# Key transposes to token-major DRAM moved later onto a fourth job queue, with the query-length row tile cleared first

A Trainium2 kernel in Tile, reviewed for correctness before it was run.

## The reference

~~~python
import math
import jax, jax.numpy as jnp
from jax import lax
import numpy as np
D_MODEL = 1024
BATCH = 1
SEQ = 1024
DEPTH = 2
N_META = 16
CHUNK = 64
N_PAD = (-N_META) % CHUNK
DN_HEADS = 4
DN_HEAD_DIM = 128
DN_WIDTH = DN_HEADS * DN_HEAD_DIM
SC_GROUPS = 4
SC_WIDTH = D_MODEL - DN_WIDTH
MIX_WIDTH = DN_WIDTH + SC_WIDTH
DN_CONV = 3
SC_CONV = 3
D_FF = ((-(-8 * D_MODEL // 3) + 255) // 256) * 256
RMS_EPS = 1e-6
L2_EPS = 1e-6
IN_SIZES = (3 * DN_WIDTH, DN_WIDTH, 2 * DN_HEADS, 2 * DN_HEADS, SC_WIDTH, SC_WIDTH, SC_WIDTH)
IN_WIDTH = 4 * DN_WIDTH + 4 * DN_HEADS + 3 * SC_WIDTH
kernel_name = "hymba_gdn_shortconv_encoder"
def rmsnorm(x, w):
    xf = x.astype(jnp.float32)
    y = xf * lax.rsqrt(jnp.mean(xf * xf, axis=-1, keepdims=True) + RMS_EPS)
    return (y * w.astype(jnp.float32)).astype(x.dtype)
def l2norm(x):
    xf = x.astype(jnp.float32)
    return xf * lax.rsqrt(jnp.sum(xf * xf, axis=-1, keepdims=True) + L2_EPS)
def depthwise_conv_centred(x, w):
    K, C = w.shape
    return lax.conv_general_dilated(
        x, w.astype(x.dtype)[:, None, :], window_strides=(1,),
        padding=[(K // 2, K // 2)], dimension_numbers=('NWC', 'WIO', 'NWC'),
        feature_group_count=C)
def chunk_gated_delta_rule(q, k, v, g, beta):
    Bsz, T, H, Dk = q.shape
    Dv = v.shape[-1]
    N = T // CHUNK
    def to_chunks(t):
        return jnp.swapaxes(t.reshape((Bsz, N, CHUNK) + t.shape[2:]), 2, 3)
    q = to_chunks(q) * (Dk ** -0.5)
    k = to_chunks(k)
    v = to_chunks(v)
    g = to_chunks(g)
    beta = to_chunks(beta)
    G = jnp.cumsum(g, axis=-1)
    incl = jnp.tril(jnp.ones((CHUNK, CHUNK), dtype=bool))
    strict = jnp.tril(jnp.ones((CHUNK, CHUNK), dtype=bool), -1)
    decay_mat = jnp.exp(jnp.where(incl, G[..., :, None] - G[..., None, :], -jnp.inf))
    kb = k * beta[..., None]
    vb = v * beta[..., None]
    M = jnp.where(strict, jnp.einsum('bnhid,bnhjd->bnhij', kb, k) * decay_mat, 0.0)
    A = M + jnp.eye(CHUNK, dtype=M.dtype)
    u = lax.linalg.triangular_solve(A, vb, left_side=True, lower=True, unit_diagonal=True)
    w = lax.linalg.triangular_solve(A, kb * jnp.exp(G)[..., None], left_side=True, lower=True,
                                    unit_diagonal=True)
    attn = jnp.einsum('bnhid,bnhjd->bnhij', q, k) * decay_mat
    q_dec = q * jnp.exp(G)[..., None]
    k_dec = k * jnp.exp(G[..., -1:] - G)[..., None]
    g_last = jnp.exp(G[..., -1])
    def step(S, inp):
        u_c, w_c, qd_c, kd_c, a_c, gl_c = inp
        v_new = u_c - jnp.einsum('bhcd,bhde->bhce', w_c, S)
        o = jnp.einsum('bhcd,bhde->bhce', qd_c, S) + jnp.einsum('bhij,bhje->bhie', a_c, v_new)
        S = S * gl_c[..., None, None] + jnp.einsum('bhcd,bhce->bhde', kd_c, v_new)
        return S, o
    S0 = jnp.zeros((Bsz, H, Dk, Dv), jnp.float32)
    xs = tuple(jnp.moveaxis(t, 1, 0) for t in (u, w, q_dec, k_dec, attn, g_last))
    _, o = lax.scan(step, S0, xs)
    o = jnp.transpose(o, (1, 0, 3, 2, 4))
    return o.reshape(Bsz, T, H, Dv)
def hybrid_mixer(h, w_in, conv_qkv_w, a_log, dt_bias, dn_norm_w, sc_conv_w, w_out):
    Bsz, L, _ = h.shape
    proj = h @ w_in.astype(h.dtype)
    idx = list(np.cumsum(IN_SIZES)[:-1])
    qkv, z, b_raw, a_raw, sc_b, sc_c, sc_h = jnp.split(proj, idx, axis=-1)
    qkv = jax.nn.silu(depthwise_conv_centred(qkv, conv_qkv_w))
    q, k, v = jnp.split(qkv, 3, axis=-1)
    q = l2norm(q.reshape(Bsz, L, DN_HEADS, DN_HEAD_DIM))
    k = l2norm(k.reshape(Bsz, L, DN_HEADS, DN_HEAD_DIM))
    v = v.reshape(Bsz, L, DN_HEADS, DN_HEAD_DIM).astype(jnp.float32)
    beta = jax.nn.sigmoid(b_raw.astype(jnp.float32)).reshape(Bsz, L, 2, DN_HEADS)
    g = -jnp.exp(a_log.astype(jnp.float32)) * jax.nn.softplus(
        a_raw.astype(jnp.float32).reshape(Bsz, L, 2, DN_HEADS) + dt_bias.astype(jnp.float32))
    def lpad(t):
        return jnp.pad(t, ((0, 0), (N_PAD, 0)) + ((0, 0),) * (t.ndim - 2))
    def flip(t):
        return jnp.flip(t, axis=1)
    qp, kp, vp, gp, bp = lpad(q), lpad(k), lpad(v), lpad(g), lpad(beta)
    o_fwd = chunk_gated_delta_rule(qp, kp, vp, gp[:, :, 0], bp[:, :, 0])
    o_bwd = flip(chunk_gated_delta_rule(flip(qp), flip(kp), flip(vp),
                                        flip(gp[:, :, 1]), flip(bp[:, :, 1])))
    o = (o_fwd + o_bwd)[:, N_PAD:]
    o = o * lax.rsqrt(jnp.mean(o * o, axis=-1, keepdims=True) + RMS_EPS)
    zf = z.astype(jnp.float32).reshape(Bsz, L, DN_HEADS, DN_HEAD_DIM)
    o = (o * dn_norm_w.astype(jnp.float32) * jax.nn.silu(zf)).reshape(Bsz, L, DN_WIDTH)
    o = o.astype(h.dtype)
    y_sc = sc_b * depthwise_conv_centred(sc_c * sc_h, sc_conv_w)
    mix = jnp.concatenate([o, y_sc], axis=-1)
    return mix @ w_out.astype(h.dtype)
def swiglu(h, w_gate_up, w_down):
    gate, up = jnp.split(h @ w_gate_up.astype(h.dtype), 2, axis=-1)
    return (jax.nn.silu(gate) * up) @ w_down.astype(h.dtype)
def setup_inputs(seed: int = 0) -> dict:
    key = jax.random.key(seed)
    ks = jax.random.split(key, 16)
    f32 = jnp.float32
    x = jax.random.normal(ks[0], (BATCH, SEQ, D_MODEL), f32)
    meta_tokens = jax.random.normal(ks[1], (N_META, D_MODEL), f32)
    norm1_w = 1.0 + 0.01 * jax.random.normal(ks[2], (DEPTH, D_MODEL), f32)
    w_in = jax.random.normal(ks[3], (DEPTH, D_MODEL, IN_WIDTH), f32) * D_MODEL ** -0.5
    conv_qkv_w = jax.random.normal(ks[4], (DEPTH, DN_CONV, 3 * DN_WIDTH), f32) * DN_CONV ** -0.5
    a_log = jnp.log(jax.random.uniform(ks[5], (DEPTH, 2, DN_HEADS), f32, minval=1.0, maxval=16.0))
    dt = jnp.exp(jax.random.uniform(ks[6], (DEPTH, 2, DN_HEADS), f32,
                                    minval=math.log(1e-3), maxval=math.log(1e-1)))
    dt_bias = dt + jnp.log(-jnp.expm1(-dt))
    dn_norm_w = 1.0 + 0.01 * jax.random.normal(ks[7], (DEPTH, DN_HEAD_DIM), f32)
    sc_conv_w = jax.random.normal(ks[8], (DEPTH, SC_CONV, SC_WIDTH), f32) * SC_CONV ** -0.5
    w_out = jax.random.normal(ks[9], (DEPTH, MIX_WIDTH, D_MODEL), f32) * MIX_WIDTH ** -0.5
    norm2_w = 1.0 + 0.01 * jax.random.normal(ks[10], (DEPTH, D_MODEL), f32)
    w_gate_up = jax.random.normal(ks[11], (DEPTH, D_MODEL, 2 * D_FF), f32) * D_MODEL ** -0.5
    w_down = jax.random.normal(ks[12], (DEPTH, D_FF, D_MODEL), f32) * D_FF ** -0.5
    final_norm_w = 1.0 + 0.01 * jax.random.normal(ks[13], (D_MODEL,), f32)
    return {"x": x, "meta_tokens": meta_tokens, "norm1_w": norm1_w, "w_in": w_in,
            "conv_qkv_w": conv_qkv_w, "a_log": a_log, "dt_bias": dt_bias,
            "dn_norm_w": dn_norm_w, "sc_conv_w": sc_conv_w, "w_out": w_out,
            "norm2_w": norm2_w, "w_gate_up": w_gate_up, "w_down": w_down,
            "final_norm_w": final_norm_w}
def reference(x, meta_tokens, norm1_w, w_in, conv_qkv_w, a_log, dt_bias, dn_norm_w,
              sc_conv_w, w_out, norm2_w, w_gate_up, w_down, final_norm_w):
    Bsz = x.shape[0]
    meta = jnp.broadcast_to(meta_tokens.astype(x.dtype)[None], (Bsz, N_META, D_MODEL))
    h = jnp.concatenate([meta, x], axis=1)
    for l in range(DEPTH):
        h = h + hybrid_mixer(rmsnorm(h, norm1_w[l]), w_in[l], conv_qkv_w[l], a_log[l],
                             dt_bias[l], dn_norm_w[l], sc_conv_w[l], w_out[l])
        h = h + swiglu(rmsnorm(h, norm2_w[l]), w_gate_up[l], w_down[l])
    h = rmsnorm(h, final_norm_w)
    return h[:, N_META:]
_drawn_inputs = setup_inputs
def setup_inputs(seed=0):
    import zlib
    import numpy as np
    out = dict(_drawn_inputs(seed))
    spreads = {}
    factors = {'meta_tokens': 2.865,
     'norm1_w': 3.116,
     'dn_norm_w': 8.0,
     'norm2_w': 6.153,
     'final_norm_w': 5.486}
    for name, (base, spread) in spreads.items():
        noise = np.random.default_rng([zlib.crc32(name.encode()), seed]).standard_normal(out[name].shape)
        drawn = base * np.exp(spread * noise) if base else spread * noise
        out[name] = __import__('jax').numpy.asarray(drawn.astype(out[name].dtype))
    for name, factor in factors.items():
        out[name] = (out[name] * factor).astype(out[name].dtype)
    return out
~~~

## The kernel before

This version passed the check below.

Parts that the change does not touch are left out, as marked.

~~~python
from contextlib import ExitStack
import concourse.bass as bass
import concourse.tile as tile
from concourse import mybir
from concourse._compat import with_exitstack
F32 = mybir.dt.float32
F32R = mybir.dt.float32r
BF16 = mybir.dt.bfloat16
AF = mybir.ActivationFunctionType
ALU = mybir.AluOpType
DEPTH = 2
D = 1024
KT = 8
NMETA = 16
L = 1040
H = 4
HD = 128
FT = 22
EPS = 1e-6
WK = 4
BIG = 1e30
C_ID, C_UT, C_LT, C_NF, C_NB, C_SEL, C_SEL2, C_MISC = 0, 128, 256, 384, 512, 640, 656, 672
C_W = 673
P_L = 65
P_N1, P_N2, P_CV, P_SC, P_DN = 0, 8, 16, 52, 64
P_W = 2 * P_L + 8
FULL = [(0, 348), (348, 694), (694, 1040)]
TAIL = [(16, 528), (528, 1040)]
LATE = [(14, 356), (356, 698), (698, 1040)]
NP = FT // 2
BLOCKS = (3, 3, 3, 2)
@with_exitstack
def trunk(ctx: ExitStack, tc: tile.TileContext, xT, w_in, w_ba, w_out, w_gu, w_dn,
          par_d, alog_d, dtb_d, cst_d, eye_d, out):
    nc = tc.nc
    sb = ctx.enter_context(tc.tile_pool(name="sb", bufs=1))
    wp = ctx.enter_context(tc.tile_pool(name="wp", bufs=3))
    dram = ctx.enter_context(tc.tile_pool(name="dram", bufs=1, space=bass.MemoryType.DRAM))
    psp = ctx.enter_context(tc.tile_pool(name="psp", bufs=2, space=bass.MemoryType.PSUM))
# ... lines 40 to 43 left out
    def big(tag, dt=F32):
        return sb.tile([128, 4, L], dt, tag=tag, name=nm(tag))
    def row(tag, dt=F32, bufs=1):
        return sb.tile([128, L], dt, tag=tag, bufs=bufs, name=nm(tag))
    def t2k(tag):
        return sb.tile([128, 4, 128], F32, tag="ck2", bufs=5, name=nm(tag))
    def c4k(tag="c"):
        return sb.tile([128, L], F32, tag="c", bufs=2, name=nm(tag))
    def bank(tag):
        return psp.tile([128, 512], F32, tag=tag, bufs={"acc": 3, "a": 1, "f": 2, "b": 2}[tag], name=nm("p" + tag))
# ... lines 54 to 65 left out
    def after(ins, prev):
        if prev is not None:
            tc.add_manual_dep(ins.ins, prev.ins.name, dep, reason="order")
# ... lines 69 to 72 left out
    act = nc.scalar.activation
    tt = nc.vector.tensor_tensor
    stt = nc.vector.scalar_tensor_tensor
    ts = nc.vector.tensor_scalar
    ptt = nc.gpsimd.tensor_tensor
    dma = nc.sync.dma_start
    adma = nc.scalar.dma_start
    qdma = nc.gpsimd.dma_start
    par = sb.tile([128, P_W], F32, name="par")
    dma(par, par_d)
    ones = sb.tile([128, 128], F32, name="ones")
    nc.vector.memset(ones, 1.0)
    epsc = sb.tile([128, 1], F32, name="epsc")
    act(out=epsc, in_=ones[:, 0:1], func=AF.Copy, scale=EPS)
    spin = bank("a")
    [mm(spin[:, 0:128], ones, ones, start=True, stop=True) for _ in range(13)]
    mmp = [None]
    evp = [None]
    jobs, jobs2, jobs3 = [], [], []
    lastw = [None, None]
    def wsplit(src, hi, lo, raw=None):
        kk = src.shape[1]
        if raw is None:
            raw = wp.tile([128, WK, 128], F32, tag="raw", bufs=2, name=nm("raw"))
        dma(raw[:, 0:kk, :], src)
        lastw[0] = act(out=hi, in_=raw[:, 0:kk, :], func=AF.Copy)
        lastw[1] = tt(out=lo, in0=raw[:, 0:kk, :], in1=hi.bitcast(F32), op=ALU.subtract)
    def wload(src, nk):
        res = []
        step = min(nk, WK)
        for k0 in range(0, nk, step):
            kk = min(step, nk - k0)
            hi = wp.tile([128, WK, 128], F32R, tag="whi", name=nm("whi"))
            lo = wp.tile([128, WK, 128], F32R, tag="wlo", name=nm("wlo"))
            wsplit(src[:, k0:k0 + kk, :], hi[:, 0:kk, :], lo[:, 0:kk, :])
            for k in range(kk):
                res.append((hi[:, k, :], lo[:, k, :]))
        return res
    def dense_by_halves(ws, xs, chunks, evac, tags):
        banks = [bank(t) for t in tags]
        K = len(xs)
        for a in range(0, K, K // 2):
            for ps, (n0, n1) in zip(banks, chunks):
                for k in range(a, a + K // 2):
                    (wh, wl), (xh, xl) = ws[k], xs[k]
                    mm(ps[:, :n1 - n0], wh, xh[:, n0:n1], start=(k == 0), stop=False)
                    mm(ps[:, :n1 - n0], wh, xl[:, n0:n1], start=False, stop=False)
                    mm(ps[:, :n1 - n0], wl, xh[:, n0:n1], start=False, stop=(k == K - 1))
                if a > 0:
                    evac(ps[:, :n1 - n0], n0, n1)
                    for q in (jobs, jobs2, jobs3):
                        f = q.pop(0) if q else None
                        if f is not None:
                            f()
    def dense(ws, xs, chunks, evac, pool=None):
        for (n0, n1) in chunks:
            n = n1 - n0
            ps = (pool or pacc)()
            K = len(xs)
            here = tc.cur_priority
            if mmp[0] is not None:
                at_prio(mmp[0])
            for k in range(K):
                (wh, wl), (xh, xl) = ws[k], xs[k]
                mm(ps[:, :n], wh, xh[:, n0:n1], start=(k == 0), stop=False)
                mm(ps[:, :n], wh, xl[:, n0:n1], start=False, stop=False)
                mm(ps[:, :n], wl, xh[:, n0:n1], start=False, stop=(k == K - 1))
            if mmp[0] is not None:
                mmp[0] = tc.cur_priority
                at_prio(here)
            here = tc.cur_priority
            if evp[0] is not None:
                at_prio(evp[0])
            evac(ps[:, :n], n0, n1)
            if evp[0] is not None:
                evp[0] = tc.cur_priority
                at_prio(here)
            for q in (jobs, jobs2, jobs3):
                f = q.pop(0) if q else None
                if f is not None:
                    f()
    def split_scaled(h, wcol, xh, xl):
        act(out=xh, in_=h, func=AF.Copy, scale=wcol)
        return stt(out=xl, in0=h, scalar=wcol, in1=xh.bitcast(F32), op0=ALU.mult, op1=ALU.subtract)
    def add_sq(h, ss, first, add=nc.vector.tensor_tensor, dve=False, prev=None):
        if first:
            after(act(out=ss, in_=h, func=AF.Square), prev)
        else:
            sq = c4k("sq")[:, 0:h.shape[1]]
            if dve:
                after(tt(out=sq, in0=h, in1=h, op=ALU.mult), prev)
            else:
                after(act(out=sq, in_=h, func=AF.Square), prev)
            add(out=ss, in0=ss, in1=sq, op=ALU.add)
    cols = {}
    spread = [None]
    def final_scale(parts):
# ... lines 170 to 175 left out
        r = sb.tile([128, 4], F32, tag="st", bufs=2, name=nm("rt"))[:, 0:nt]
        act(out=r, in_=ps[:, 0:nt], func=AF.Sqrt, scale=1.0 / D, bias=cols["eps"])
        nc.vector.reciprocal(out=r, in_=r)
        dg = t2k("dg")[:, 0:nt, :]
        spread[0] = tt(out=dg, in0=ident.unsqueeze(1).to_broadcast([128, nt, 128]), in1=r.unsqueeze(2).to_broadcast([128, nt, 128]), op=ALU.mult)
# ... lines 181 to 184 left out
    def finish_bc(ss, n0, n1, dst, ps=None):
# ... lines 186 to 191 left out
        act(out=r, in_=ps[:, 0:e], func=AF.Sqrt, scale=1.0 / D, bias=cols["eps"])
        nc.vector.reciprocal(out=r, in_=r)
        dma(dst[:, 0:e], r.rearrange("(a b) c -> a b c", b=32)[:, 0, :])
        if 4 * e == L:
# ... lines 196 to 198 left out
    S = [(("a0", "a1", "a2"), "a3"), (("b0", "b1", "b2"), "b3")]
    def new_x(tags):
        (t0, t1, t2), r = tags
        A, B, C = big(t0, F32R), big(t1, F32R), big(t2, F32R)
        R = [row(r, F32R, 3) for _ in range(3)] + [row(r + "f", F32R)]
# ... lines 204 to 221 left out
    def first_sums(m0):
# ... lines 223 to 229 left out
        if m0 == 4:
            finish_bc(ss, 0, L, dram.tile([4, 260], F32, name=nm("rsd")), fps[0])
    jobs.extend([None, lambda: first_sums(0), lambda: first_sums(4)])
    ident = sb.tile([128, 128], F32, name="ident")
    utri = sb.tile([128, 128], F32, name="utri")
    ltri = sb.tile([128, 128], F32, name="ltri")
    sel = sb.tile([128, 36], F32, name="sel")
    sel2 = sb.tile([32, 16], F32, name="sel2")
    misc = sb.tile([128, 1], F32, name="misc")
    dma(ident, cst_d[:, C_ID:C_ID + 128])
    dma(utri, cst_d[:, C_UT:C_UT + 128])
    dma(ltri, cst_d[:, C_LT:C_LT + 128])
    nc.vector.memset(sel, 0.0)
    nc.vector.memset(sel[:, 3:4], 1.0)
    dma(sel2, cst_d[0:32, C_SEL2:C_SEL2 + 16])
    dma(misc, cst_d[:, C_MISC:C_MISC + 1])
    mask16 = misc[:, 0:1]
    cols["eps"] = epsc
    alog = sb.tile([128, 2, 8], F32, name="alog")
    dtb = sb.tile([128, 2, 8], F32, name="dtb")
# ... lines 250 to 252 left out
    for l in range(DEPTH):
        last = l == DEPTH - 1
        X, Y = S[l % 2], S[1 - l % 2]
        pcol = lambda c: par[:, l * P_L + c:l * P_L + c + 1]
        rstd = ss
        base = tc.cur_priority
# ... lines 259 to 269 left out
        def to_row_late(t):
            def f(ps, n0, n1):
                nc.vector.tensor_copy(t[:, n0:n1], ps)
            return f
        def trow():
            return row(Y[1], F32, 3)
        def conv(src, dst, wc, prev=None, a=0):
            b = a + 2 if a else 0
            after(act(out=dst[:, b:L], in_=src[:, b:L], func=AF.Copy, scale=pcol(wc + 1)), prev)
            stt(out=dst[:, max(b, 1):L], in0=src[:, max(b, 1) - 1:L - 1], scalar=pcol(wc), in1=dst[:, max(b, 1):L], op0=ALU.mult, op1=ALU.add)
            stt(out=dst[:, b:L - 1], in0=src[:, b + 1:L], scalar=pcol(wc + 2), in1=dst[:, b:L - 1], op0=ALU.mult, op1=ALU.add)
        szd = dram.tile([4, 128, L], F32, name=nm("szd"))
        yd = dram.tile([4, 128, L], F32, name=nm("yd"))
        vkd = dram.tile([9, 128, 2, 512], F32, name=nm("vkd"))
        qkd = dram.tile([9, 128, 512], F32, name=nm("qkd"))
        gd = dram.tile([72, 128], F32, name=nm("gd"))
        rnd = dram.tile([8, L], F32, name=nm("rnd"))
        od = dram.tile([9, 128, 512], F32, name=nm("od"))
        hd = dram.tile([KT, 128, L], F32, name=nm("hd"))
        m0d = dram.tile([2, 2, 4, 16, 16], F32, name=nm("m0d"))
        rsd = [dram.tile([4, 260], F32, name=nm("rsd")) for _ in range(2)]
        off = sb.tile([128, 2, 128], F32, tag="off", name=nm("off"))
# ... lines 292 to 299 left out
        def gates():
# ... lines 301 to 311 left out
            def small(n):
                return sb.tile([128, 2, 9, 4], F32, tag=n, name=nm(n))
# ... lines 314 to 325 left out
            ts(out=sv[2], in0=sv[1], scalar1=2.0, scalar2=None, op0=ALU.add)
            nc.vector.reciprocal(out=sv[2], in_=sv[2])
            tt(out=sv[1], in0=sv[1], in1=sv[2], op=ALU.mult)
            tt(out=sv[2], in0=sv[1], in1=sv[1], op=ALU.mult)
# ... lines 330 to 349 left out
            grows = gt[0:72, 2, 0:128]
            nc.vector.tensor_copy(grows, psT[0:72, 0:128])
            dma(gd, grows)
            tt(out=fl(nGb), in0=fl(negG), in1=sv[0][:, 72:144], op=ALU.subtract)
# ... lines 354 to 359 left out
        kq = {"q": big(Y[0][1]), "k": big(Y[0][0])}
        QT, KTt = kq["q"], kq["k"]
        if last:
            nc.gpsimd.memset(QT[:, :, 0:16], 0.0)
        def normalise(dst, l2, r):
            r4 = row(Y[1] + "f")[:, 0:260]
            act(out=r4, in_=l2[:, 0:260], func=AF.Sqrt, scale=1.0, bias=epsc)
            nc.vector.reciprocal(out=r4, in_=r4)
            for h in range(H):
                qdma(rnd[r + h].rearrange("(a c) -> a c", a=4), r4.rearrange("(a b) c -> a b c", b=32)[:, h, :])
            for h in range(H):
                bc = c4k("bc")
                qdma(bc, rnd[r + h].partition_broadcast(128))
                tt(out=dst[:, h, :], in0=dst[:, h, :], in1=bc, op=ALU.mult)
        B = [slice(32 * b, 32 * b + 32) for b in range(4)]
        def to_tokens(src, half, col, q, prev=None):
            s0 = 16 + 512 * half
            kt = t2k("kt").rearrange("p a b -> p (a b)")
            after(nc.vector.transpose(out=kt, in_=src[:, s0:s0 + 512]), prev)
            for a in range(4):
                q(vkd[1 + 4 * half:5 + 4 * half, :, col[0], col[1] + 32 * a:col[1] + 32 * a + 32].rearrange("c (b i) j -> i (c b) j", i=32),
                  kt[B[a]].rearrange("i (t j) -> i t j", j=32))
        def k_turn(h, half):
            if half is None:
                kt = t2k("kt")[:, :, 0:32]
                after(nc.vector.transpose(out=kt, in_=KTt[:, :, 0:32]), subs["end"])
                for a in range(4):
                    dma(vkd[0, 0:16, 1, :].rearrange("i (h a j) -> a i h j", h=4, a=4)[a], kt[32 * a:32 * a + 16])
            else:
                to_tokens(KTt[:, h, :], half, (1, 128 * h), dma, subs["end"])
        at0 = [sb.tile([16, 4, 16], F32, tag=f"at0{d}", name=nm("at0")) for d in range(2)]
        P0 = [sb.tile([16, 4, 16], F32, tag=f"P0{d}", name=nm("P0")) for d in range(2)]
        dirs0 = [0] if last else [0, 1]
        dtd = dram.tile([9, 2, 128, 512], F32, name=nm("dtd"))
        Pd, Pv = [], []
        Z0 = P0
        def span(c):
            return (16, 0) if c == 0 else (128, 16 + 128 * (c - 1))
        ptm = []
        def chunk_p(c):
            if not Pd:
                Pd.extend(sb.tile([128, 4 * L], F32, tag=f"P{d}", name=nm("P")) for d in range(2))
                Pv.extend(p[:, 0:4096].rearrange("p (q i) -> p q i", i=128) for p in Pd)
                p_ = sb.tile([128, 4 * L], F32, tag=Y[0][2], name=nm("ptm"))
                ptm.extend(p_[:, 512 * i:512 * i + 512].rearrange("p (h i) -> p h i", h=4) for i in range(8))
            n, s0 = span(c)
            kk = bank("b").rearrange("p (h i) -> p h i", h=4)
            for h in range(H):
                mm(kk[0:n, h, 0:n], KTt[:, h, s0:s0 + n], KTt[:, h, s0:s0 + n], start=True, stop=True)
            for d in (dirs0 if c == 0 else (0, 1)):
                gr = ptm[(2 * c + d) % 8]
# ... lines 411 to 433 left out
        def chunk_a(c):
            n, s0 = span(c)
            qk = bank("b").rearrange("p (h i) -> p h i", h=4)
            low(lambda: [mm(qk[0:n, h, 0:n], KTt[:, h, s0:s0 + n], QT[:, h, s0:s0 + n], start=True, stop=True) for h in range(H)])
            if c > 0:
                raw = t2k("qk")
# ... lines 440 to 446 left out
        tmp0 = []
        subs = {}
        Tm = None
        def sub_start():
            nonlocal Tm
            tmp0.append(big(Y[0][2]))
            Tm = sb.tile([128, 2, 128], F32, tag="off", name=nm("Tm")).rearrange("p a b -> p (a b)")
            v = [tmp0[0][:, i, 0:1024] for i in range(4)]
            for d in range(2):
# ... lines 456 to 458 left out
                for b in range(4):
                    act(out=dg[B[b]], in_=Pv[d][B[b], :, B[b]], func=AF.Copy)
                nc.vector.transpose(out=W, in_=dg.rearrange("p q i -> p i q"))
                subs[d] = W, Xi
        def substitute(d):
            W, Xi = subs[d]
            prev = subs.get("end")
            for j in (range(0, 31) if d == 0 else range(31, 0, -1)):
                i0, i1, a0, a1 = (j + 1, 32, 0, j + 1) if d == 0 else (0, j, j, 32)
                sh = [128, i1 - i0, a1 - a0]
                t = Tm[:, 0:sh[1] * sh[2]].rearrange("p (a b) -> p a b", a=sh[1])
                after(tt(out=t, in0=W[:, i0:i1, j:j + 1].to_broadcast(sh), in1=Xi[:, j:j + 1, a0:a1].to_broadcast(sh), op=ALU.mult), prev)
                prev = None
                subs["end"] = tt(out=Xi[:, i0:i1, a0:a1], in0=Xi[:, i0:i1, a0:a1], in1=t, op=ALU.subtract)
        def invert(d):
            P_ = Pv[d]
            W, Xi = subs[d]
            tmp = tmp0[0] if d == 0 else big(Y[0][2])
            XB = tmp[:, 3, 0:1024].rearrange("p (q c) -> p q c", q=32)
            ZB = W.rearrange("p a b -> p (a b)").rearrange("p (q i) -> p q i", q=32)
            nc.vector.transpose(out=XB.rearrange("p q c -> p c q"), in_=Xi.rearrange("p i c -> p c i"))
            nc.vector.transpose(out=ZB.rearrange("p q i -> p i q"), in_=Xi)
            for b in range(4):
                act(out=P_[B[b], :, B[b]], in_=ZB[B[b]], func=AF.Copy)
            pairs = [(0, 1), (2, 3)] if d == 0 else [(3, 2), (1, 0)]
            QS = tmp[:, 2, 0:1024].rearrange("p (q c) -> p q c", q=32)
# ... lines 485 to 488 left out
            def first():
                for qs in halves:
                    ps = fb(32)
                    low(lambda: [mm(ps[B[s], q - qs.start, :], P_[B[f], q, B[s]], XB[B[f], q, :], start=True, stop=True, skip_group_check=True)
                                 for q in range(qs.start, qs.stop) for (f, s) in pairs])
                    for (f, s) in pairs:
                        act(out=QS[B[s], qs, :], in_=ps[B[s]], func=AF.Copy, scale=-1.0)
            def second():
                for qs in halves:
                    ps = fb(32)
                    low(lambda: [mm(ps[B[f], q - qs.start, :], QS[B[s], q, :], P_[B[s], q, B[s]], start=True, stop=True, skip_group_check=True)
                                 for q in range(qs.start, qs.stop) for (f, s) in pairs])
                    for (f, s) in pairs:
                        act(out=P_[B[f], qs, B[s]], in_=ps[B[f]], func=AF.Copy)
            def third():
                f, s = pairs[0]
                fo, so = 32 * (f % 2), 32 * (s % 2)
                for qs in halves:
                    ps = fb(32)
                    low(lambda: [mm(ps[B[s], q - qs.start, :], P_[B[s], q, B[s]], QS[B[s], q, :], start=True, stop=True) for q in range(qs.start, qs.stop)])
                    act(out=X64[B[s], qs, fo:fo + 32], in_=ps[B[s]], func=AF.Copy)
                    nc.vector.tensor_copy(X64[B[f], qs, fo:fo + 32], XB[B[f], qs, :])
                    nc.vector.tensor_copy(X64[B[s], qs, so:so + 32], XB[B[s], qs, :])
                    nc.vector.memset(X64[B[f], qs, so:so + 32], 0.0)
            F_, S_ = (slice(0, 64), slice(64, 128)) if d == 0 else (slice(64, 128), slice(0, 64))
            def merges(a, b):
# ... lines 515 to 526 left out
            steps = [(0, None), (1, 0), (2, 1), (3, 2), (None, 3)]
            return [first, second, third] + [lambda a=a, b=b: merges(a, b) for a, b in steps]
        l2s = {}
        def sums(which, q, sq_):
            if which not in l2s:
                l2s[which] = bank("f")
            for j, (n0, n1) in enumerate([(260 * j, 260 * j + 260) for j in range(4)]):
                mm(l2s[which][32 * j:32 * j + 32, :n1 - n0], sel[:, 3 - q:35 - q], sq_[:, n0:n1], start=(q == 0), stop=(q == 3), skip_group_check=True)
            if q == 3 and which == "k":
                normalise(KTt, l2s["k"], 4)
            elif q == 3:
                query_lengths(l2s["q"])
        def query_lengths(l2):
            r4 = t2k("r4").rearrange("p a b -> p (a b)")[:, 0:260]
            nc.vector.tensor_copy(r4, l2[:, 0:260])
            for h in range(H):
                qdma(rnd[h].rearrange("(a c) -> a c", a=4), r4.rearrange("(a b) c -> a b c", b=32)[:, h, :])
            rows = t2k("rows").rearrange("p a b -> p (a b)")[0:36, 0:128]
            for h in range(H):
                qdma(rows[9 * h:9 * h + 1, 0:16], rnd[h:h + 1, 0:16])
                qdma(rows[9 * h + 1:9 * h + 9, :], rnd[h, 16:L].rearrange("(c p) -> c p", p=128))
            def turn():
                ps = pa()
                low(lambda: nc.tensor.transpose(ps[:, 0:36], rows, ident[0:36, 0:36]))
                ts(out=g[:, 0].rearrange("p c h -> p h c"), in0=ps[:, 0:36].rearrange("p (h c) -> p h c", h=4), scalar1=HD * EPS, scalar2=HD * EPS * EPS, op0=ALU.mult, op1=ALU.add)
            jobs.append(turn)
        def lengths(which, q, row_, buf):
            b = 16 if last and which == "q" else 0
            act(out=row_[:, b:L], in_=row_[:, b:L], func=AF.Silu)
            act(out=buf, in_=row_, func=AF.Square)
            jobs.append(lambda: sums(which, q, buf))
        seq = (4, 5, 6, 7, 0, 1, 2, 3)
        for pos, i in enumerate(seq):
            hh = pos % 4
# ... lines 561 to 569 left out
            def convolved(hi=None, lo=None, i=i, hh=hh, t=t, late=late):
                if late:
                    after(tt(out=t, in0=t, in1=rstd, op=ALU.mult), lo)
                dst = (QT if i < 4 else KTt)[:, hh, :]
                conv(t, dst, P_CV + 3 * i, hi, q0 if i < 4 else 0)
                if i >= 4:
# ... lines 576 to 588 left out
            if pos == 3:
                jobs2.extend([None, None, None] + [lambda c=c: chunk_p(c) for c in range(9)])
        for hh in range(4):
            lengths("q", hh, QT[:, hh, :], c4k("sq"))
        qs_ = jobs[-4:]
        del jobs[-4:]
        jobs.extend([None, None, None, lambda: [f() for f in qs_]])
        assert not jobs2
        sub_start()
        substitute(0)
        mmp[0] = base + 1000000
        def z_tile(m):
# ... lines 601 to 603 left out
            act(out=t, in_=t, func=AF.Silu)
            nc.gpsimd.tensor_scalar(out=t, in0=t, scalar1=pcol(P_DN), scalar2=1.0, op0=ALU.mult, op1=ALU.mult)
            dma(szd[m][:, o0:L], t)
        def low(f):
            here = tc.cur_priority
            at_prio(mmp[0])
            f()
            mmp[0] = tc.cur_priority
            at_prio(here)
        def v_store(i, v, c0):
            if c0 == 0:
                vm = t2k("vm")[:, 0, 0:32]
                nc.vector.transpose(out=vm, in_=v[:, 0:32])
                for a in range(4):
                    adma(vkd[0, 0:16, 0, 128 * i + 32 * a:128 * i + 32 * a + 32], vm[32 * a:32 * a + 16])
            else:
                to_tokens(v, c0 // 4, (0, 128 * i), adma)
        ca = [0, 1, 8, 2, 7, 3, 6, 4, 5]
        for i in range(4):
            t = trow()
            if i == 0:
                turns = [(0, None)] + [(h, half) for half in range(2) for h in range(H)]
                jobs2.extend([lambda n=n: [k_turn(*a) for a in turns[2 * n:2 * n + 2]] for n in range(5)] + [None])
            if i == 2:
                jobs2.extend([None if last and c == 0 else lambda c=c: chunk_a(c) for c in ca])
            if i == 3:
                jobs3.extend([None] * (2 * l) + invert(0))
            inproj(8 + i, to_row(t))
            v = trow() if i % 2 == 0 else row(Y[1] + "f")
            conv(t, v, P_CV + 3 * (8 + i))
            act(out=v, in_=v, func=AF.Silu)
            jobs.extend([lambda i=i, v=v, c0=c0: v_store(i, v, c0) for c0 in (0, 1, 5)])
        def sc_tile(i):
            t0 = trow()
            inproj(16 + 3 * i, to_row(t0), chunks=qchunks)
            ptt(out=t0[:, q0:L], in0=t0[:, q0:L], in1=rstd[:, q0:L], op=ALU.mult)
            def times(t):
                def f(ps, n0, n1):
# ... lines 642 to 652 left out
                ptt(out=t2[:, o0:L], in0=t2[:, o0:L], in1=rstd[:, o0:L], op=ALU.mult)
                inproj(18 + 3 * i, times(t2), chunks=ochunks)
            return t2
        y3 = None
        for j, q in enumerate((4, 5, 0, 6, 7, 1, 2, 3)):
            if j == 3:
                jobs3.extend(invert(1))
            if q < 4:
                y3 = sc_tile(q)
            else:
                z_tile(q - 4)
            if j == 0:
                substitute(1)
        mmp[0] = None
        evp[0] = None
        assert not (jobs or jobs2 or jobs3)
        top = tc.cur_priority
        rec = sb.tile([128, 4 * L], F32, tag=Y[0][2], name=nm("rec"))
        O = QT
        St = [t2k("S") for _ in range(2)]
        vvs = [c4k("vv") for _ in range(2)]
        bk = [[bank("f"), bank("f")], [bank("b"), bank("b")]]
        fin = row(Y[1] + "f")
        nfin = [0]
        done = set()
        def v4(t, p=128):
            return t[0:p].rearrange("p (h e) -> p h e", h=4)
        def scan_step(d, c, first, final):
            n = 16 if c == 0 else 128
            s0 = 0 if c == 0 else 16 + 128 * (c - 1)
            base = d * 2048
            V, K, A, Dt = (rec[:, base + 512 * i:base + 512 * i + 512].rearrange("p (h e) -> p h e", h=4) for i in range(4))
            need_o = not (c == 0 and d == 0)
            again = need_o and (c == 0 or c in done)
            Qs = [QT[:, h, s0:s0 + n] for h in range(4)]
            ob = None
# ... lines 689 to 709 left out
            else:
                ks = b0
                for h in range(H):
                    mm(ks[0:n, h, :], KTt[:, h, s0:s0 + n], St[d][:, h, :], start=True, stop=True)
                r = vn
                for h in range(H):
# ... lines 716 to 754 left out
            if not final:
                for h in range(H):
                    if first:
                        nc.vector.tensor_copy(St[d][:, h, :], su[:, h, :])
                    else:
                        stt(out=St[d][:, h, :], in0=St[d][:, h, :], scalar=gl[:, d, c, h:h + 1], in1=su[:, h, :], op0=ALU.mult, op1=ALU.add)
# ... lines 761 to 772 left out
        def finalize(c, n, s0, ob, pof):
# ... lines 774 to 778 left out
            st = sb.tile([128, 4], F32, tag="st", bufs=2, name=nm("st"))
# ... lines 780 to 782 left out
            act(out=st[0:n], in_=st[0:n], func=AF.Sqrt)
            nc.vector.reciprocal(out=st[0:n], in_=st[0:n])
            tt(out=o, in0=o, in1=st[0:n].unsqueeze(2).to_broadcast([n, 4, 128]), op=ALU.mult)
            for h in range(H):
# ... lines 787 to 829 left out
        oh, ol = (sb.tile([128, 4, L], F32R, tag=f"P{d}", name=nm("o")) for d in range(2))
        E = (L - o0) // 4
        NB = 2 * E
# ... lines 833 to 838 left out
        os_ = [(oh[:, h, :], ol[:, h, :]) for h in range(H)]
        def half(ap, z):
            v = ap.rearrange("p (g e) -> p g e", g=4) if len(ap.shape) == 2 else ap.rearrange("p k (g e) -> p k g e", g=4)
            s = slice(1, 3) if z == 0 else slice(0, 4, 3)
# ... lines 843 to 854 left out
        def out_part(z, m):
            dense(out_weights(m), os_, hcut[z], add_h(m), pwide)
            v, sv = half(hr[m][:, o0:L], z), half(ss[:, o0:L], z)
            if m == 0:
                act(out=sv, in_=v, func=AF.Square)
# ... lines 860 to 868 left out
        def t_split(T, src, z, k0):
            hi, lo = (t[:, k0:k0 + 2, :].rearrange("p k (g e) -> p k g e", g=2) for t in T)
            s = half(src[:, k0:k0 + 2, o0:L], z)
            act(out=hi, in_=s, func=AF.Copy)
            tt(out=lo, in0=s, in1=hi.bitcast(F32), op=ALU.subtract)
        def hx(k, z):
            return half(hr[k][:, o0:L], z)
        def t_split_w(T, k, z):
            hi, lo = (t[:, k % 4, :].rearrange("p (g e) -> p g e", g=2) for t in T)
# ... lines 878 to 880 left out
        ad = dram.tile([FT, 128, L], F32, name=nm("ad"))
        ring = [None]
        wn = [0]
        def wslot(early=False):
            i = 0 if early else wn[0] % 7
            wn[0] += not early
            if i in (0, 2, 4):
                return tuple(wp.tile([128, WK, 128], F32R, tag=t, name=nm(t)) for t in ("whi", "wlo"))
# ... lines 889 to 900 left out
        TURN = ("acc", "f", "acc", "b", "acc", "f", "b", "a")
# ... lines 902 to 904 left out
        CW = E if E * 4 > 1024 else NB
        NJ = NB // CW
# ... lines 907 to 914 left out
        def raw4(tag):
            if tag == "raw":
                return wp.tile([128, WK, 128], F32, tag="raw", bufs=2, name=nm("raw"))
            return t2k("rw")
        def part(t, z, j):
            v = half(t[:, o0:L], z)
            return v[:, j, :] if NJ == 2 else v
        def loc(t, j):
# ... lines 923 to 926 left out
        NE = 4
# ... lines 928 to 942 left out
        npar = sb.tile([128, 4], F32, tag="npar", name=nm("npar"))
        ts(out=npar, in0=par[:, l * P_L + P_N2:l * P_L + P_N2 + 4], scalar1=-1.0, scalar2=None, op0=ALU.mult)
        X0, X1 = hb
        T = {}
# ... lines 947 to 988 left out
        SEVEN = ("P2", "P5", "P3", "P1", "P6", "P7", "P4")
        BH = {"P2": (1, 0), "P3": (1, 1), "P1": (0, 0), "P7": (0, 0)}
        NBK = len(BLOCKS)
        NU = 4 * NBK
        UNITS = [(p, b, m) for p in SEVEN for b in range(NBK) for m in range(4)]
        td = dram.tile([NP, 128, NB], F32, name=nm("td"))
        dw = {}
        nr = [0, 0, 0]
        S_UP = 8
# ... lines 998 to 1025 left out
        def s_sum(which, n, room=None):
            S = s_raw(n)
            if which == "S1":
                r, o = room or (s_room(), s_room())
                tt(out=S, in0=a_load(r, 1, 0, n), in1=a_load(o, 1, 1, n), op=ALU.add)
            elif which == "S2":
# ... lines 1032 to 1042 left out
        def w_unit(u):
# ... lines 1044 to 1046 left out
            if i in (0, 4, 6):
                hi, lo = (wp.tile([128, WK, 128], F32R, tag=t, name=nm(t)).rearrange("p a b -> p (a b)")[:, 0:384] for t in ("whi", "wlo"))
# ... lines 1049 to 1068 left out
        def b_load(fh, z, i):
            c0 = NB * (nr[1] % 5)
            nr[1] += 1
            to = dw["B"][:, c0:c0 + NB]
            dma(to.rearrange("p (g e) -> p g e", g=2), half(ad[NP * fh + i][:, o0:L], z))
            return to
        def t_slot(t):
# ... lines 1076 to 1096 left out
        LEAD = 5
        under = [[] for _ in UNITS]
        for n in range(NU):
            if n >= S_UP:
                under[n - 4].append(lambda n=n: s_sum("S1", n))
            under[n + NU + 1].append(lambda n=n: s_sum("S2", n))
            under[n + 4 * NU - 2].append(lambda n=n: s_sum("S3", n))
        for t in range(4, NP * 7):
            i = t % NP
            under[max(0, NU * (t // NP) + 4 * (i // 3) - 5 + i % 3)].append(lambda t=t: t_pair(t))
        for u in range(LEAD, len(UNITS)):
            under[u - LEAD].append(lambda u=u: w_unit(u))
        def down_begins(p):
            if p is p1_[0]:
# ... lines 1111 to 1123 left out
        for f in range(FT):
# ... lines 1125 to 1130 left out
            W = {}
            end = f == FT - 1
            if f >= NE:
                W["A11"] = w_op(A11)
            if end:
                W["A12"] = w_op(A12)
            tt(out=s1t, in0=A21, in1=A22, op=ALU.add)
# ... lines 1138 to 1141 left out
            tt(out=A21, in0=A11, in1=A21, op=ALU.subtract)
            for n, a in ([("S3", A21), ("A22", A22), ("S4", s2t)] if end else
                         [("S4", s2t), ("S3", A21), ("A12", A12), ("A22", A22)]):
                if f >= NE or n != "A12":
                    W[n] = w_op(a)
            g, u = early[f] if f < NE else (row((X[1], Y[1])[f % 2] + "f"), row(X[1], F32, 3))
# ... lines 1148 to 1156 left out
            def p3(j):
                prod(ps["c", j], W["S4"], T["B22"], j, False)
                (gadd if end else gset)(ps["c", j], j)
            def p6(j):
                prod(ps["b", j], W["S2"], T["T2"], j, True)
                (gset if end else gadd)(ps["b", j], j)
            def gset(p, j):
                tt(out=part(g, 1, j), in0=pin(p), in1=part(u, 0, j), op=ALU.add)
# ... lines 1165 to 1176 left out
            p1_ = (p2, p6, p7)
            if end:
                for p in (p1, p2, p5, p6, p7, p4, p3):
                    for j in range(NJ):
# ... lines 1181 to 1192 left out
            if f < NP:
                tt(out=gv[:, 0:NB].rearrange("p (g e) -> p g e", g=2), in0=half(uv, 1), in1=half(uv, 0), op=ALU.subtract)
                dma(td[f], gv[:, 0:NB])
            s_under(f)
# ... lines 1197 to 1200 left out
        def squares(q, z):
            v, sv = hx(q, z), half(ss[:, o0:L], z)
            if z not in summed:
                act(out=sv, in_=v, func=AF.Square)
# ... lines 1205 to 1211 left out
        def split_next(q, z):
            xh, xl = (half(t[:, o0:L], z) for t in x[q])
            split_scaled(hx(q, z), par[:, (l + 1) * P_L + P_N1 + q:(l + 1) * P_L + P_N1 + q + 1], xh, xl)
        def next_rows(q):
            if q == 0:
                x.clear()
                A = big(Y[0][0], F32R)
                x.extend((A[:, 2 * k, :], A[:, 2 * k + 1, :]) for k in range(2))
            elif q == 2:
                R = [row(Y[1], F32R, 3) for _ in range(3)] + [row(Y[1] + "f", F32R)]
                x.extend((R[2 * k], R[2 * k + 1]) for k in range(2))
            else:
                B, C = big(Y[0][1], F32R), big(Y[0][2], F32R)
                x.extend((t[:, 2 * k, :], t[:, 2 * k + 1, :]) for t in (B, C) for k in range(2))
        def put(u, f, *a):
            under[u].append(lambda: f(*a))
        U1, U6, U7 = 4 * NU, 5 * NU, 6 * NU
        if not last:
# ... lines 1230 to 1247 left out
        else:
            for q in range(4):
# ... lines 1250 to 1254 left out
                put(U7 + q // 2, weigh, hx(4 + q, 1), 4 + q)
        def scaled(bc, pieces, rows=range(KT), prev=None):
            for m in rows[::2]:
                for q in (m, m + 1):
# ... lines 1259 to 1266 left out
        TO = {"P2": (0, 0, ALU.add), "P1": (0, 0, ALU.add), "P5": (1, 1, ALU.add), "P3": (0, 1, ALU.add),
              "P6": (0, 1, ALU.add), "P7": (1, 1, ALU.add), "P4": (1, 0, ALU.add)}
        FIRST = {"P2": (0, 0), "P5": (1, 1), "P3": (0, 1), "P7": (1, 0)}
# ... lines 1270 to 1333 left out
_NAMES = ["xT", "w_in", "w_ba", "w_out", "w_gu", "w_dn", "par", "alog", "dtb", "cst", "eye"]
def layout(**inp):
# ... lines 1336 to 1339 left out
    a["xT"] = np.ascontiguousarray(h.T).reshape(8, 128, L)
    def tiles(w, kt):
        d, k, m = w.shape
        return np.ascontiguousarray(w.reshape(d, kt, 128, m // 128, 128).transpose(0, 3, 2, 1, 4))
# ... lines 1344 to 1380 left out
def kernel(**inputs):
# ... lines 1382 to 1387 left out
    for name in _NAMES:
        arrays[f"in_{name}"] = lay[name]
        args.append(nc.dram_tensor(f"in_{name}", lay[name].shape, mybir.dt.from_np(lay[name].dtype), kind="ExternalInput").ap())
    args.append(nc.dram_tensor("out_0", (8, 128, 1024), F32, kind="ExternalOutput").ap())
# ... lines 1392 to 1397 left out
~~~

## The change

The nine `k_turn` jobs, which turn the normalised keys into token-major rows of `vkd`, move from the first value projection to the last one. They get their own queue `jobs4`, drained one per projection chunk beside `jobs`, `jobs2` and `jobs3`. Emitted that late they no longer need a manual edge behind `subs["end"]`, so the vector engine is free to place them in the gaps of the substitution. The tile `rows` is zeroed before its DMAs, so the transpose in `turn` reads only defined bytes.

~~~diff
--- before.py
+++ after.py
@@ -87,9 +87,9 @@
     spin = bank("a")
     [mm(spin[:, 0:128], ones, ones, start=True, stop=True) for _ in range(13)]
     mmp = [None]
     evp = [None]
-    jobs, jobs2, jobs3 = [], [], []
+    jobs, jobs2, jobs3, jobs4 = [], [], [], []
     lastw = [None, None]
     def wsplit(src, hi, lo, raw=None):
         kk = src.shape[1]
         if raw is None:
@@ -119,9 +119,9 @@
                     mm(ps[:, :n1 - n0], wh, xl[:, n0:n1], start=False, stop=False)
                     mm(ps[:, :n1 - n0], wl, xh[:, n0:n1], start=False, stop=(k == K - 1))
                 if a > 0:
                     evac(ps[:, :n1 - n0], n0, n1)
-                    for q in (jobs, jobs2, jobs3):
+                    for q in (jobs, jobs2, jobs3, jobs4):
                         f = q.pop(0) if q else None
                         if f is not None:
                             f()
     def dense(ws, xs, chunks, evac, pool=None):
@@ -146,9 +146,9 @@
             evac(ps[:, :n], n0, n1)
             if evp[0] is not None:
                 evp[0] = tc.cur_priority
                 at_prio(here)
-            for q in (jobs, jobs2, jobs3):
+            for q in (jobs, jobs2, jobs3, jobs4):
                 f = q.pop(0) if q else None
                 if f is not None:
                     f()
     def split_scaled(h, wcol, xh, xl):
@@ -381,13 +381,13 @@
                   kt[B[a]].rearrange("i (t j) -> i t j", j=32))
         def k_turn(h, half):
             if half is None:
                 kt = t2k("kt")[:, :, 0:32]
-                after(nc.vector.transpose(out=kt, in_=KTt[:, :, 0:32]), subs["end"])
+                after(nc.vector.transpose(out=kt, in_=KTt[:, :, 0:32]), None)
                 for a in range(4):
                     dma(vkd[0, 0:16, 1, :].rearrange("i (h a j) -> a i h j", h=4, a=4)[a], kt[32 * a:32 * a + 16])
             else:
-                to_tokens(KTt[:, h, :], half, (1, 128 * h), dma, subs["end"])
+                to_tokens(KTt[:, h, :], half, (1, 128 * h), dma)
         at0 = [sb.tile([16, 4, 16], F32, tag=f"at0{d}", name=nm("at0")) for d in range(2)]
         P0 = [sb.tile([16, 4, 16], F32, tag=f"P0{d}", name=nm("P0")) for d in range(2)]
         dirs0 = [0] if last else [0, 1]
         dtd = dram.tile([9, 2, 128, 512], F32, name=nm("dtd"))
@@ -541,8 +541,9 @@
             nc.vector.tensor_copy(r4, l2[:, 0:260])
             for h in range(H):
                 qdma(rnd[h].rearrange("(a c) -> a c", a=4), r4.rearrange("(a b) c -> a b c", b=32)[:, h, :])
             rows = t2k("rows").rearrange("p a b -> p (a b)")[0:36, 0:128]
+            nc.gpsimd.memset(rows, 0.0)
             for h in range(H):
                 qdma(rows[9 * h:9 * h + 1, 0:16], rnd[h:h + 1, 0:16])
                 qdma(rows[9 * h + 1:9 * h + 9, :], rnd[h, 16:L].rearrange("(c p) -> c p", p=128))
             def turn():
@@ -620,11 +621,11 @@
                 to_tokens(v, c0 // 4, (0, 128 * i), adma)
         ca = [0, 1, 8, 2, 7, 3, 6, 4, 5]
         for i in range(4):
             t = trow()
-            if i == 0:
+            if i == 3:
                 turns = [(0, None)] + [(h, half) for half in range(2) for h in range(H)]
-                jobs2.extend([lambda n=n: [k_turn(*a) for a in turns[2 * n:2 * n + 2]] for n in range(5)] + [None])
+                jobs4.extend([lambda a=a: k_turn(*a) for a in turns])
             if i == 2:
                 jobs2.extend([None if last and c == 0 else lambda c=c: chunk_a(c) for c in ca])
             if i == 3:
                 jobs3.extend([None] * (2 * l) + invert(0))
@@ -664,9 +665,9 @@
             if j == 0:
                 substitute(1)
         mmp[0] = None
         evp[0] = None
-        assert not (jobs or jobs2 or jobs3)
+        assert not (jobs or jobs2 or jobs3 or jobs4)
         top = tc.cur_priority
         rec = sb.tile([128, 4 * L], F32, tag=Y[0][2], name=nm("rec"))
         O = QT
         St = [t2k("S") for _ in range(2)]
~~~

## The check

The check is the build for the chip, then a run in the instruction-level simulator with its race detector on. The run must end, and the outputs must be finite and agree with the reference within bounds. The ways it can end:

A. it passes
B. a data race: two accesses to the same memory (SBUF, PSUM or DRAM) that nothing orders, a PSUM bank conflict among them
C. a semaphore race: a wait that different increments can meet, or an increment or clear that is not ordered with a wait and can change what the wait sees
D. deadlock or hang: instructions wait on each other for ever, whether the build finds the cycle, the simulator stops, or the run times out
E. NaN or inf turns up in an output or on the way
F. wrong values: finite, but they differ from the reference by more than the check allows
G. a read of memory that was never written or still holds another tile's data, or an access out of bounds
H. the build refuses the kernel: no space, an operand or instruction that the hardware rules do not allow, or a check of the builder such as low-precision accumulation
I. the chip stops the program with an error

## The review, before the run

The change affects program order, the `ck2` slots and one partly written tile. No arithmetic on the keys changes.

**Queue draining.** `turns` holds 1 + 2·4 = 9 entries, and `jobs4` gets nine single calls at `i == 3`, before `inproj(8 + i, ...)`. Both `dense` and `dense_by_halves` now pop `jobs4`. With three chunks in that projection and three in each of `z_tile(0)` and `z_tile(1)`, nine pops come by `j == 1`. With two-chunk tiles in the last layer, the following `sc_tile` still supplies the rest. The extended assert would catch a leftover. The lambda binds `a=a`, so each turn keeps its own arguments.

**jobs2 alignment.** Before, four pairs, a single turn and a `None` filled six pops, and `chunk_a` started at `i == 2`. Now `jobs2` is empty until `i == 2`, so `chunk_a` starts at the same place.

**KTt.** It is written by `conv`, the Silu in `lengths` and `normalise`, all earlier in program order. The scan still reads it through `KTt[:, h, s0:s0 + n]`, so it is live and unmodified when the late turns read it. `tmp0` uses `Y[0][2]` and the value rows use `Y[1]`; neither is the tag of `KTt`, `Y[0][0]`.

**vkd.** Key columns go to index 1 of the third axis and value columns to index 0, so the sync and scalar DMAs write disjoint elements. The consumer is the scan, whose `rec` is created after the assert, so every write precedes the reads in program order and Tile orders them. The left-out lines could hold an earlier read of `vkd`, but nothing shown suggests one.

**Dropped edge.** `after(..., subs["end"])` only placed the transposes behind the substitution on the vector engine. The substitution works on `W`, `Xi` and `Tm`, and `k_turn` touches none of them. `after(x, None)` does nothing, and `to_tokens` defaults to `prev=None`. The data edges on `KTt` and `kt` remain. `substitute(1)` keeps its own edge.

**ck2 slots, five of them.** Each `kt` is written and read by DMA inside one job. One pop can add a value `kt`, a `chunk_a` `raw` and a key `kt`, and the lifetimes shown do not cross jobs. The longer holder is `rows`, from the fourth pop to `turn` at about the eighth. Between them the old code had three key tiles and three value tiles; now the three key tiles are gone. Pressure there falls. Running in program order is a valid schedule and every manual edge shown points forward, so no slot cycle appears.

**rows.** This place deserves the least trust. The DMAs fill `rows[9h, 0:16]` and the eight following rows in full, leaving columns 16 to 127 of rows 0, 9, 18 and 27 unwritten. `turn` transposes all 36×128 against `ident[0:36, 0:36]`. Earlier, six key tiles passed through `ck2` before `rows`; now the slot may be fresh in layer 0, where a NaN could spread across a whole output partition. `nc.gpsimd.memset(rows, 0.0)` covers exactly the range read. It precedes the `qdma` writes, and Tile tracks the write-after-write through a semaphore.

The zeros become 128·1e-12 in `g` for chunk 0, rows 16 and up. That is finite, and chunk 0 has only 16 tokens, so the finalising shown stops at `n`.

**Other partial tiles that might have leaned on old slot contents.** `r4` is copied on all 128 partitions from a bank whose four 32-row strips are each written for 260 columns. `vm` and the `kt` tiles are fully written by their transposes in the region read. `raw` exists only for `c > 0`, where n = 128.

**Operand rules.** The memset is on SBUF, starts at partition 0 and spans 36 partitions. The transposes and DMA patterns are unchanged. No PSUM tile, bank or accumulation flag changes.

Chances: A 89%, B 2%, C 1%, D 3%, E 1%, F 1%, G 2%, H 1%, I 0%.

Forecast: A

## The result

The version passed the check. It also gave the right result on a Trainium2 chip.

## An earlier try

An earlier version of this change produced NaN or inf:

~~~text
NonfiniteError: pa_203_1804 has 448 nan elements, 9.722222222222223%
~~~

From that version to this one:

~~~diff
--- before.py
+++ after.py
@@ -536,18 +536,19 @@
                 normalise(KTt, l2s["k"], 4)
             elif q == 3:
                 query_lengths(l2s["q"])
         def query_lengths(l2):
             r4 = t2k("r4").rearrange("p a b -> p (a b)")[:, 0:260]
             nc.vector.tensor_copy(r4, l2[:, 0:260])
             for h in range(H):
                 qdma(rnd[h].rearrange("(a c) -> a c", a=4), r4.rearrange("(a b) c -> a b c", b=32)[:, h, :])
             rows = t2k("rows").rearrange("p a b -> p (a b)")[0:36, 0:128]
+            nc.gpsimd.memset(rows, 0.0)
             for h in range(H):
                 qdma(rows[9 * h:9 * h + 1, 0:16], rnd[h:h + 1, 0:16])
                 qdma(rows[9 * h + 1:9 * h + 9, :], rnd[h, 16:L].rearrange("(c p) -> c p", p=128))
             def turn():
                 ps = pa()
                 low(lambda: nc.tensor.transpose(ps[:, 0:36], rows, ident[0:36, 0:36]))
                 ts(out=g[:, 0].rearrange("p c h -> p h c"), in0=ps[:, 0:36].rearrange("p (h c) -> p h c", h=4), scalar1=HD * EPS, scalar2=HD * EPS * EPS, op0=ALU.mult, op1=ALU.add)
             jobs.append(turn)
         def lengths(which, q, row_, buf):
~~~

## Which parts matter

Each of these was run through the same check:

- the change without its part at lines 123 to 123 (from `for q in (jobs, jobs2, jobs3):`) of the kernel before: passed the check
- the change without its part at lines 545 to 545 (from `for h in range(H):`) of the kernel before: produced NaN or inf ("NonfiniteError: pa_203_1804 has 448 nan elements, 9.722222222222223%")

## Why

**The row tile decides this change.** `query_lengths` takes `rows` as a 36 × 128 view of a `ck2` tile. For each head, one DMA fills `rows[9 * h:9 * h + 1, 0:16]` and another fills the next eight rows in full. Columns 16 to 127 of rows 0, 9, 18 and 27 get no data: 4 × 112 = 448 elements.

`turn` then transposes all of it with `nc.tensor.transpose(ps[:, 0:36], rows, ident[0:36, 0:36])`. The earlier try stopped with 448 NaN elements, 9.722222222222223%. That share makes the total 4608 = 128 × 36, exactly the transposed tile. The NaN are therefore the unwritten elements, flagged in a tile on the way, not in the final output.

The added `nc.gpsimd.memset(rows, 0.0)` gives those elements a value. Two runs show it is needed: the earlier try, and the change without that part, both failed with the same message.

**Why the move exposed it.** The kernel before had no memset and passed. There `jobs2` ran pairs of `k_turn` from the first value projection. With three chunks, 3 × 2 = 6 key tiles were emitted before the fourth pop of `jobs` reached `query_lengths`. Six tiles go through five `ck2` slots, so `rows` probably took a slot that already held finite values. With the turns moved to `i == 3`, those tiles come after `rows`, which can then take a slot whose bytes were never written. The slot assignment is not shown, so this is an inference that fits the count.

**Order of the clear.** The memset stands before the two `qdma` calls that fill the tile, and its range is the whole of `rows`. Tile orders the overlapping writes, and the run with the race detector passed. Placed after the DMAs, the memset would erase the lengths and leave finite wrong values in `g`; not run.

The zeros become `HD * EPS * EPS` in chunk 0 from token 16 on. Chunk 0 has 16 tokens (`span` gives `(16, 0)`), and the shown part of `finalize` works on `0:n`.

**Dropped edges.** The transposes read `KTt` and write a fresh `kt`. The substitution works on `W`, `Xi` and `Tm`. `after(..., None)` adds nothing, and the data edges on `KTt`, `kt` and `vkd` remain. The old edge was only a placement choice. Kept at the new place, turns emitted after `substitute(1)` would wait for its end, because `subs["end"]` is updated there; not run.

**Draining `jobs4`.** Nine entries are queued and popped one per chunk, and `assert not (jobs or jobs2 or jobs3 or jobs4)` guards the end. The change without the `jobs4` pop in `dense_by_halves` also passed, so the pops in `dense` are enough. That edit is harmless and not needed for the result.

**`vkd`.** Keys go to `col[0]` equal to 1 and values to 0, so the late key stores and the value stores touch different elements. The loads fall in lines left out; the pass is the evidence that they come after the stores.

**Not settled.** No run tells why the unwritten columns in the kernel before were accepted. No run measures whether the new placement is faster.

## On a chip

The version gave the right result on a Trainium2 chip, so little is left open for it. Whether the version without the memset would also be right on a chip is not run; the shown part of `finalize` stops at the 16 tokens of chunk 0, but the lines that read `g` are left out.

## The review in hindsight

The forecast was right, and the paragraph on `rows` decided it. It found the unwritten columns of rows 0, 9, 18 and 27, saw that six key tiles had passed through `ck2` before, and closed the suspicion with the memset line. The NaN count of the earlier try fits this exactly.

One detail was too strong: "a NaN could spread across a whole output partition". The message counts 448 elements, which is 4 × 112, the unwritten ones alone. A spread over 36 columns on 112 partitions would have given 4032. In the simulator this transpose moved the values without mixing them. The slip did not touch the forecast.

The review also listed the `jobs4` pop in `dense_by_halves` beside the one in `dense`; the run without it passed, so the latter alone suffices for the draining.

## What to carry to other kernels

When work that uses a shared slot pool is moved later, look for tiles that are only partly written and then read whole; they may have relied on finite bytes left by the moved work. Count the elements the writes leave out: here 4 × 112 matched the NaN count of the failing run exactly. Here a clear of the full range that is read, placed before the partial writes, ended the failure; check also that the later code can take the cleared values.
